# A change to a kernel

A Trainium2 kernel in raw Bass. Each change is traced through the code before it is run; then its result is given, and at the end why.

## The inputs

From the reference program:

~~~python
D_MODEL = 2048
BATCH = 1
SEQ = 256
DEPTH = 1
N_MEM = 256
D_MIX = D_MODEL
RET_WIDTH = D_MIX // 2
LRU_WIDTH = D_MIX - RET_WIDTH
RET_HEADS = 4
RET_HEAD_DIM = RET_WIDTH // RET_HEADS
RET_CHUNK = 128
ROPE_BASE = 10000.0
LRU_BLOCKS = 8
LRU_BLOCK_DIM = LRU_WIDTH // LRU_BLOCKS
LRU_CONV = 4
LRU_C = 8.0
XA_HEADS = 4
XA_HEAD_DIM = D_MODEL // XA_HEADS
D_FF = 5632
FFN_CONV = 3
EPS = 1e-6
IN_COLS = 4 * RET_WIDTH + 2 * LRU_WIDTH
kernel_name = 'hymba_retention_rglru_block'
~~~

The reference program's inputs, by name, type and shape:

~~~text
x: float32 [1, 256, 2048]
mem: float32 [1, 256, 2048]
positions: int32 [1, 256]
norm1_g: float32 [1, 2048]
w_in: float32 [1, 2048, 6144]
ret_g: float32 [1, 1024]
rg_conv_w: float32 [1, 4, 1024]
rg_conv_b: float32 [1, 1024]
rg_wa: float32 [1, 8, 128, 128]
rg_ba: float32 [1, 8, 128]
rg_wx: float32 [1, 8, 128, 128]
rg_bx: float32 [1, 8, 128]
rg_lambda: float32 [1, 1024]
w_out: float32 [1, 2048, 2048]
norm2_g: float32 [1, 2048]
norm_mem_g: float32 [1, 2048]
xa_wq: float32 [1, 2048, 2048]
xa_wk: float32 [1, 2048, 2048]
xa_wv: float32 [1, 2048, 2048]
xa_wo: float32 [1, 2048, 2048]
norm3_g: float32 [1, 2048]
ffn_w_up: float32 [1, 2048, 11264]
ffn_conv_w: float32 [1, 3, 11264]
ffn_conv_b: float32 [1, 11264]
ffn_w_down: float32 [1, 5632, 2048]
final_g: float32 [2048]
~~~

## The kernel

This version passes the check below. Parts that the changes do not touch are left out, as marked.

~~~python
from contextlib import ExitStack
import numpy as np
import concourse.bass as bass
from concourse import mybir
F32 = mybir.dt.float32
F32R = mybir.dt.float32r
I32 = mybir.dt.int32
ALU = mybir.AluOpType
ACT = mybir.ActivationFunctionType
AX_X = mybir.AxisListType.X
ds = bass.ds
P = 128
D = 2048
T = 256
TT = T // P
KT = D // P
# ... lines 17 to 22 left out
FF = 5632
EPS = 1e-6
NF = FF // P
GF = 4
NG = NF // GF
# ... lines 28 to 34 left out
C_Q = C_OP + 16
C_XO = C_Q + KT
C_F = C_XO + 16
NC = C_F + 2 * NF + NF
W_YU, W_H, W_Q = 0, 16, 40
# ... lines 40 to 45 stand in the diff
O_RETG = 4 * KT
O_CW = O_RETG + R // P
O_CB = O_CW + 4 * LB
O_BA, O_BX, O_LAM = O_CB + LB, O_CB + 2 * LB, O_CB + 3 * LB
O_INV = O_LAM + LB
O_FC = O_INV + 1
NCOL = O_FC + 4 * 2 * NF
class Chain:
    def __init__(self, eng, sem):
        self.eng, self.sem, self.base, self.n, self.reg, self.per = eng, sem, 0, 0, 0, 0
    def value(self):
        return self.reg * self.per + (self.base + self.n)
    def link(self, ins):
        ins.then_inc(self.sem, 1)
        self.n += 1
        self.eng.wait_ge(self.sem, self.value())
    def mark(self, ins):
        ins.then_inc(self.sem, 1)
        self.n += 1
    def wait(self):
        self.eng.wait_ge(self.sem, self.value())
# ... lines 67 to 73 left out
def build(nc, stream, cols, xin, memin, xt_in, memt_in, first_in, pos, gates, decay, ident_in, gfin_in, out):
    with ExitStack() as ctx:
        def sb(name, shape, dt=F32):
            return ctx.enter_context(nc.sbuf_tensor(name, shape, dt))
        def sem(name):
            return ctx.enter_context(nc.semaphore(name))
# ... lines 80 to 82 left out
        xT = sb("xT", [P, KT, 2, T], F32R)
        with ExitStack() as lent:
            lent.enter_context(nc.sbuf_tensor("mix_low", [P, 12, 2, T], F32))
# ... lines 86 to 88 left out
        kT = sb("kT", [P, KT, T])
# ... lines 90 to 97 left out
        tmp = sb("tmp", [P, 7, T])
        ssum = sb("ssum", [P, TT, 8])
        rcol = sb("rcol", [P, 5, TT])
        sm_ = sb("sm_", [P, 8, TT])
# ... lines 102 to 104 left out
        with ExitStack() as early:
            gel, dmask, scrg, scr, vbuf = (early.enter_context(nc.sbuf_tensor(n, shape, F32)) for n, shape in (
# ... lines 107 to 109 left out
        p_head = sb("p_head", [P, 2, 2, T], F32R)
        sb("scr_high", [P, 2, T])
        v_heads = sb("v_heads", [P, 2, TT, XD], F32R)
        mem_rows = [b[:].rearrange("p a b -> p (a b)") for b in (vbuf, gel)]
        lru_t = xres[:, 0, :].rearrange("p (n t) -> p n t", n=LB)
# ... lines 115 to 120 stand in the diff
        first_mem = hl[:].rearrange("p a b -> p (a b)")[:, :KT + T]
        km_rows = vbuf[:, 0, :].rearrange("p (t c) -> p t c", t=TT)
        km_blocks = vbuf[:, 1, :].rearrange("p (q j t b) -> p q j t b", q=4, j=4, t=TT)
        zout = vm
        Q_BANKS = (4, 0, 4, 2)
        rows_of = kT[:, 0:4, :].rearrange("p (t h) c -> p t (h c)", t=TT)
        blocks = kT[:, 4:8, :].rearrange("p q (j t b) -> p q j t b", j=4, t=TT)
        turned = [kT[:, 8 + 4 * i:12 + 4 * i, :] for i in range(2)]
# ... lines 129 to 131 left out
        raw_landed = [sem(f"raw_landed{i}") for i in range(4)]
        hi_done, lo_done, panels_used = sem("hi_done"), sem("lo_done"), sem("panels_used")
        hl_copied = sem("hl_copied")
        half_landed = [sem(f"half_landed{i}") for i in range(2)]
        half_hi, half_lo = sem("half_hi"), sem("half_lo")
        par_in, ident_in_s, pos_in, mask_in, fpar_in = (sem(n) for n in ("par_in", "id_in", "pos_in", "mask_in", "fpar_in"))
        mem_in = [sem(f"mem_in{i}") for i in range(len(MEM_PIECES))]
        mem_rows_in, x_rows_in, halves_set = sem("mem_rows_in"), sem("x_rows_in"), sem("halves_set")
        ones_set = sem("ones_set")
        chain_v, chain_a = sem("chain_v"), sem("chain_a")
        mt_hi, mt_lo = sem("mt_hi"), sem("mt_lo")
        ss_done, ms_ready, rt_ready, diag_ready, row_done, row_read = (
            sem(n) for n in ("ss_done", "ms_ready", "rt_ready", "diag_ready", "row_done", "row_read"))
        x_in, xt_hi, xt_lo = sem("x_in"), sem("xt_hi"), sem("xt_lo")
        km_kept, km_turned, km_moved = sem("km_kept"), sem("km_turned"), sem("km_moved")
        gw_in, un_ready, uc0_done, uc_ready, yn_ready, gates_done, i_ready = (
            sem(n) for n in ("gw_in", "un_ready", "uc0_done", "uc_ready", "yn_ready", "gates_done", "i_ready"))
        trig_r, trig_s, lam_e0, lam_e1 = sem("trig_r"), sem("trig_s"), sem("lam_e0"), sem("lam_e1")
        lru_s, lru_h, lru_hi, lru_lo = sem("lru_s"), sem("lru_h"), sem("lru_hi"), sem("lru_lo")
        qk_ready, s_done, sm_ready, r_done, ssr_done, msr_ready, rtr_ready, rn_ready = (
            sem(n) for n in ("qk_ready", "s_done", "sm_ready", "r_done", "ssr_done", "msr_ready", "rtr_ready", "rn_ready"))
        t_done, ret_o, ret_hi, ret_lo, g_ready, sg_done = (
            sem(n) for n in ("t_done", "ret_o", "ret_hi", "ret_lo", "g_ready", "sg_done"))
        xres_in, gfin_sem = sem("xres_in"), sem("gfin_in")
        stage_ready, stage_squared, stage_turned, stage_moved, nt_tr, nt_hi, nt_lo, tok_scale = (
            sem(n) for n in ("stage_ready", "stage_squared", "stage_turned", "stage_moved", "nt_tr", "nt_hi", "nt_lo", "tok_scale"))
        qT_ready, sc_done, nb_ready, p_ready, pn_ready, pt_done, pT_ready, v_ready, pv_done, ot_hi, ot_lo = (
            sem(n) for n in ("qT_ready", "sc_done", "nb_ready", "p_ready", "pn_ready", "pt_done", "pT_ready", "v_ready",
                             "pv_done", "ot_hi", "ot_lo"))
        q_kept, q_turned, q_moved_act, q_moved_dve = (
# ... lines 162 to 167 stand in the diff
        fin_prod, fin_added, fin_rms, out_sem = sem("fin_prod"), sem("fin_added"), sem("fin_rms"), sem("out_sem")
        out_ready = [sem("out_ready_dve"), sem("out_ready_act")]
        def f32(ap):
            return ap.bitcast(F32)
        def stage(g, tt):
            return xres[:, tt, (g % 4) * CG:(g % 4 + 1) * CG]
# ... lines 174 to 179 stand in the diff
            return bank.rearrange("p (a b) -> p a b", a=2)
        block = ctx.enter_context(nc.Block())
        @block.sync
        def _(sp):
            def load_mem(r):
                k0, k1 = MEM_PIECES[r]
                sp.dma_start(kT[:, k0:k1, :], memt_in[:, k0:k1, :]).then_inc(mem_in[r], 16)
# ... lines 187 to 220 left out
        def _(pe):
# ... lines 222 to 241 left out
            def wide(m, pr, lhs, kts, banks, start, stop, mid=None, before=None):
                for s in range(2):
                    if not before:
                        pe.wait_ge(lo_done, 4 * m + (2 * pr + s + 1))
                    for k in range(2):
                        kt = kts[2 * s + k]
                        if before:
                            before(kt, s, k)
                        w = slice(k * CG, (k + 1) * CG)
                        hi, lo = whi[:, 2 * pr + s, w], wlo[:, 2 * pr + s, w]
                        first, end = start and s + k == 0, stop and s + k == 2
                        for tt in range(TT):
                            x_hi = lhs[:, kt, 0, tt * P:(tt + 1) * P]
                            x_lo = lhs[:, kt, 1, tt * P:(tt + 1) * P]
                            o = ps[:, banks + tt, :]
                            mm(o, x_hi, hi, first, False)
                            mm(o, x_hi, lo, False, False)
                            last = mm(o, x_lo, hi, False, end)
                    last.then_inc(panels_used, 1)
                    if s == 0 and mid:
                        mid()
# ... lines 263 to 267 left out
            def norm_tr(g):
                pe.wait_ge(stage_ready, 2 * g + 2)
                for j in range(4):
                    if j % 2 == 0:
                        pe.wait_ge(nt_lo, 4 * g - 2 + j // 2 * 2)
                    bank = bankA if j < 2 else bankB
                    for tt in range(TT):
                        last = nc.tensor.transpose(bank[:, (j % 2) * T + tt * P:(j % 2) * T + (tt + 1) * P],
                                                   stage(g, tt)[:, j * P:(j + 1) * P], ident[:])
                    if j % 2:
                        last.then_inc(nt_tr, 1)
# ... lines 279 to 305 left out
            for n in range(2, 16):
                g, kp = VM_ORDER[n % 8]
# ... lines 308 to 365 left out
            for half in range(2):
                for n, (g, kp) in enumerate(WIDE_ORDER):
                    k0 = (8, 12, 0, 4)[kp]
                    if half == 0 and n == 1:
                        ret_tr(RH)
                    if half == 0:
                        if kp < 2:
                            pe.wait_ge(lru_lo, 4 * kp + 4)
                        else:
                            pe.wait_ge(ret_lo, 4 * (kp - 1))
                    mid = (lambda: norm_tr(2)) if n == 7 and half else None
# ... lines 377 to 405 left out
            for h in range(XH):
                for n in range(4):
                    mid = None
                    if h == 0:
                        pe.wait_ge(nt_lo, 4 * n + 4)
                        mid = (lambda: norm_tr(3)) if n == 0 else None
                    elif n == 0 and h > 1:
                        mid = lambda: attend(h - 1)
                    elif n > 1:
                        mid = lambda: (scores, probs_tr)[n - 2](h)
                    wide(C_Q // 2 + 2 * h + n // 2, n % 2, xT, range(4 * n, 4 * n + 4), Q_BANKS[h], n == 0, n == 3, mid)
            for half in range(2):
                for n, (g, kp) in enumerate(WIDE_ORDER):
                    if half == 0:
                        pe.wait_ge(ot_lo, 2 * kp + 2)
                    mid = None
                    if half == 0 and n == 0:
# ... lines 423 to 444 stand in the diff
                up_wide(m, 1)
                down(m + 4, g)
            for m in (NC // 2 - 14, NC // 2 - 10):
                up_wide(m, 0)
                up_wide(m, 1)
            down(NC // 2 - 6, NG - 2)
            down(NC // 2 - 4, NG - 1, GF)
# ... lines 452 to 465 left out
        def _(act):
            ch = Chain(act, chain_a)
            A = nc.scalar.activation
            def split(m, pr, s):
                act.wait_ge(raw_landed[2 * pr + s], 16 * m + 32)
                act.wait_ge(panels_used, 4 * m + (2 * pr + s + 1))
                A(whi[:, 2 * pr + s, :], raw[:, 2 * pr + s, :], ACT.Copy).then_inc(hi_done, 1)
            def step(m, pr, do0=None, do1=None, do2=None):
                act.wait_ge(panels_used, 4 * m + (2 * pr + 2))
                if do0:
                    do0()
                split(m, pr, 0)
                if do1:
                    do1()
                split(m, pr, 1)
                if do2:
                    do2()
            def copy_hl(pr):
                A(hl[:, pr, :], ps[:, 4 + pr, T:], ACT.Copy).then_inc(hl_copied, 1)
            def sqrt_ms(n):
                act.wait_ge(ms_ready, n + 1)
                A(sm_[:, 1, :], sm_[:, 0, :], ACT.Sqrt).then_inc(rt_ready, 1)
            def hi_tiles(src, dst, gain, f0, s):
                for j in range(2):
                    A(dst[:, f0 + j, 0, :], src[:, j, :], ACT.Copy,
                      scale=par[:, ds(f0 + (gain + j), 1)]).then_inc(s, 1)
# ... lines 492 to 495 left out
            def mem_hi(r):
                act.wait_ge(mem_in[r], 16)
                for f in range(*MEM_PIECES[r]):
                    A(mixT[:, f, 0, :], mem_tile(f), ACT.Copy, scale=first_mem[:, f:f + 1]).then_inc(mt_hi, 1)
            def first_half(s, half):
                act.wait_ge((half_landed, raw_landed)[half][s], 16)
                w = slice(half * CG, (half + 1) * CG)
                A(whi[:, s, w], raw[:, s, w], ACT.Copy).then_inc((half_hi, hi_done)[half], 1)
            def first(s):
                act.wait_ge(raw_landed[s], 16)
                A(whi[:, s, :], raw[:, s, :], ACT.Copy).then_inc(hi_done, 1)
# ... lines 507 to 520 left out
            def squares_done(n):
                A(sm_[:, 2, :], ssum[:, :, 0], ACT.Copy).then_inc(ss_done, 1)
# ... lines 523 to 526 left out
            def load_mem(r):
                k0, k1 = MEM_PIECES[r]
                act.dma_start(kT[:, k0:k1, :], memt_in[:, k0:k1, :]).then_inc(mem_in[r], 16)
# ... lines 530 to 601 left out
            act.dma_start(dmask[:], decay).then_inc(mask_in, 16)
            def lru_root(n):
                if not isinstance(n, int) or n > 0:
                    act.wait_ge(lru_h, n)
                A(tmp[:, 4, :], lru_t[:, n, :], ACT.Sqrt, scale=-1.0).then_inc(lru_s, 1)
            def lru_part(n):
                act.wait_ge(lru_h, n + 1)
                A(mixT[:, LB + n, 0, :], tmp[:, 5, :], ACT.Copy).then_inc(lru_hi, 1)
# ... lines 610 to 620 left out
            def ret_parts(h1):
                act.wait_ge(ret_o, 2 * h1)
                for e in range(2):
                    A(mixT[:, 2 * (h1 - 1) + e, 0, :], scr[:, 6 + e, :], ACT.Copy).then_inc(ret_hi, 1)
            def ret_squares(h):
                act.wait_ge(r_done, h + 1)
                for it in range(TT):
                    if it:
                        act.wait_ge(ssr_done, 2 * h + 1)
                    A(tmp[:, 6, :], bankB[:, it * RD:(it + 1) * RD], ACT.Square,
                      accum_out=sm_[:, 4, it:it + 1]).then_inc(ssr_done, 1)
            def ret_root(h):
                act.wait_ge(msr_ready, h + 1)
                A(sm_[:, 6, :], sm_[:, 5, :], ACT.Sqrt).then_inc(rtr_ready, 1)
# ... lines 635 to 645 left out
            def stage_squares(g):
                act.wait_ge(stage_ready, 2 * g + 2)
                for tt in range(TT):
                    if g + tt:
                        act.wait_ge(stage_squared, 2 * g + tt)
                    A(junk[:], stage(g, tt), ACT.Square, accum_out=ssum[:, tt, g % 4:g % 4 + 1]).then_inc(stage_squared, 1)
# ... lines 652 to 656 left out
            def move_stage(g, *parts):
                i = 2 * (g // 4) + g % 2
                act.wait_ge(stage_turned, 2 * i + 2)
                for i in parts:
                    for q in range(4):
                        A(st_turned[g % 2][q * 32:(q + 1) * 32].rearrange("p j (t i b) -> p j t i b", t=TT, i=4)[:, :, :, i, :],
                          st_blocks[i * 32:(i + 1) * 32, q], ACT.Copy).then_inc(stage_moved, 1)
# ... lines 664 to 669 stand in the diff
                    step(m + n // 2, n % 2, extra0.get(n), extra.get(n), extra2.get(n))
                step(m + 3, 0, None, None, lambda: stage_squares(g0))
                step(m + 3, 1, None, None, lambda: stage_squares(g1))
                step(m + 4, 0, None, lambda: move_stage(g0, 0), lambda: move_stage(g0, 1))
                step(m + 4, 1, None, lambda: move_stage(g0, 2), lambda: move_stage(g0, 3))
                step(m + 5, 0, None, lambda: [turned_hi(g0, gain, b) for b in range(2)], lambda: move_stage(g1, 0))
# ... lines 676 to 681 stand in the diff
            def exps(h):
                act.wait_ge(nb_ready, h + 1)
                for tt in range(TT):
                    A(scr[:, tt, :], bankA[:, tt * T:(tt + 1) * T], ACT.Exp, scale=sm_[:, 4, tt:tt + 1],
                      bias=sm_[:, 6, tt:tt + 1], accum_out=sm_[:, 7, tt:tt + 1]).then_inc(p_ready, 1)
            def take_values(h1):
                A(v_heads[:, 0], vm[:, :, ds(XD * h1 - XD, XD)], ACT.Copy).then_inc(v_hi_done, 1)
            def probs_hi(h1):
                act.wait_ge(pt_done, h1)
                A(p_head[:, 0], two(bankB), ACT.Copy).then_inc(p_hi_done, 1)
            def keys_hi(h):
                A(k_head[:, 0], kT[:, ds(4 * h, 4), :], ACT.Copy).then_inc(k_hi_done, 1)
            def keep_query(h):
                for tt in range(TT):
                    A(q_rows[:, tt, :], ps[:, Q_BANKS[h] + tt, :], ACT.Copy).then_inc(q_kept, 1)
            def move_query(h, i):
                act.wait_ge(q_turned, 2 * h + 2)
                for q in range(4):
                    A(*q_move(i, q), ACT.Copy).then_inc(q_moved_act, 1)
            def query_hi(h):
                act.wait_ge(q_moved_act, 8 * h + 8)
                act.wait_ge(q_moved_dve, 8 * h + 8)
                A(q_hi[:], tmp[:, 0:4, :], ACT.Copy).then_inc(q_hi_done, 1)
            def out_parts(h1):
                act.wait_ge(pv_done, h1)
                for b in range(2):
                    A(mixT[:, ds(4 * h1 + (2 * b - 4), 2), 0, :], two((bankA, bankB)[b]), ACT.Copy).then_inc(ot_hi, 1)
# ... lines 709 to 725 left out
            def keep_rows(half):
                for tt in range(TT):
                    A(rows_of[:, tt, :], ps[:, 4 + 2 * half + tt, :], ACT.Copy,
                      scale=rcol[:, 3, tt:tt + 1]).then_inc(rows_kept, 1)
            def move_blocks(g, half, i):
                act.wait_ge(blocks_turned, 4 * g + (2 * half + 2))
                for q in range(4):
                    A(turned[half][q * 32:(q + 1) * 32].rearrange("p j (t i b) -> p j t i b", t=TT, i=4)[:, :, :, i, :],
                      blocks[i * 32:(i + 1) * 32, q], ACT.Copy).then_inc(blocks_moved, 1)
            def set_taps(g, half, k0):
                act.wait_ge(blocks_moved, 32 * g + (16 * half + 16))
                for k in (k0, k0 + 1):
                    c = 4 * (8 * g + (2 * k + half)) + O_FC
                    A(conv[half][:, k, :], turned[half][:, k, :], ACT.Identity, scale=par[:, ds(c + 2, 1)],
                      bias=par[:, ds(c + 3, 1)]).then_inc(tap_set, 1)
            def silu4(g):
                act.wait_ge(gate_taps, 4 * g + 4)
                A(conv[0], conv[0], ACT.Silu).then_inc(gate_silu, 1)
# ... lines 744 to 754 stand in the diff
                else:
                    at(0, None, None, (lambda: hidden_hi(g - 1)) if short else None)
                    at(1)
                    at(2)
                at(3, lambda: keep_rows(0))
                at(4, None, lambda: move_blocks(g, 0, 0), lambda: move_blocks(g, 0, 1))
                at(5, (lambda: hidden_hi(g - 1, k0)) if full else None,
                   lambda: move_blocks(g, 0, 2), lambda: move_blocks(g, 0, 3))
                at(6, lambda: set_taps(g, 0, 0), lambda: set_taps(g, 0, 2))
                at(7, lambda: keep_rows(1))
                if downs:
                    at(8, None, lambda: move_blocks(g, 1, 0), lambda: move_blocks(g, 1, 1))
                    at(9, None, lambda: move_blocks(g, 1, 2), lambda: move_blocks(g, 1, 3))
# ... lines 768 to 776 stand in the diff
            ffn_pass(NC // 2 - 10, NG - 1, "full", True, GF)
            for n in range(NCG):
                step(NC // 2 - 4 + n // 2, n % 2, None, None, None if n else lambda: hidden_hi(NG - 1, 2 * GF))
            def squares(n, tt, done):
                act.wait_ge(fin_added, 2 * NCG * (NG - 1) + done + 1)
                if done:
                    act.wait_ge(ss_done, 2 + done)
                A(junk[:], xres[:, tt, n * CG:(n + 1) * CG], ACT.Square,
                  accum_out=ssum[:, tt, n:n + 1]).then_inc(ss_done, 1)
# ... lines 786 to 788 left out
            for tt in range(TT):
# ... lines 790 to 792 left out
                A(sm_[:, 1, tt:tt + 1], sm_[:, 0, tt:tt + 1], ACT.Sqrt).then_inc(rt_ready, 1)
                act.wait_ge(fin_rms, tt + 1)
                for n in (3, 1):
                    z = zout[:, tt, n * CG:(n + 1) * CG]
                    A(z, z, ACT.Copy, scale=rcol[:, 4, tt:tt + 1]).then_inc(out_ready[1], 1)
        @block.vector
        def _(dve):
# ... lines 800 to 805 left out
            def step(m, pr, do0=None, do1=None, do2=None):
                dve.wait_ge(panels_used, 4 * m + (2 * pr + 2))
                if do0:
                    do0()
                split(m, pr, 0)
                if do1:
                    do1()
                split(m, pr, 1)
                if do2:
                    do2()
# ... lines 816 to 818 left out
            def lo_tiles(src, dst, gain, f0, s):
                for j in range(2):
                    V.scalar_tensor_tensor(out=dst[:, f0 + j, 1, :], in0=src[:, j, :],
                                           scalar=par[:, ds(f0 + (gain + j), 1)], in1=f32(dst[:, f0 + j, 0, :]),
                                           op0=ALU.mult, op1=ALU.subtract).then_inc(s, 1)
            def mean_of(src):
                V.tensor_scalar(sm_[:, 0, :], src, 1.0 / D, EPS, ALU.mult, ALU.add).then_inc(ms_ready, 1)
            def inv_root(n):
                dve.wait_ge(rt_ready, n + 1)
# ... lines 828 to 841 left out
            def first_half(s, half):
                dve.wait_ge((half_hi, hi_done)[half], s + 1)
                w = slice(half * CG, (half + 1) * CG)
                ins = V.tensor_tensor(wlo[:, s, w], raw[:, s, w], f32(whi[:, s, w]), ALU.subtract)
                ins.then_inc((half_lo, lo_done)[half], 1)
            def first(s):
# ... lines 848 to 965 left out
            def rotate(d):
# ... lines 967 to 972 left out
                V.tensor_tensor(scr[:, d + 1, :], scr[:, d + 1, :], p2, ALU.add).then_inc(qk_ready, 1)
# ... lines 974 to 977 left out
            def lru_scan(n):
# ... lines 979 to 982 left out
                V.tensor_tensor(tmp[:, 5, :], lru_t[:, n, :], gel[:, n, :], ALU.mult).then_inc(lru_h, 1)
            def lru_split(n):
                dve.wait_ge(lru_hi, n + 1)
                V.tensor_tensor(mixT[:, LB + n, 1, :], tmp[:, 5, :], f32(mixT[:, LB + n, 0, :]), ALU.subtract).then_inc(lru_lo, 1)
# ... lines 987 to 991 left out
            for n in range(8):
                do0 = (lambda: v_out(n - 6)) if n >= 6 else None
# ... lines 994 to 997 left out
            def mask_scores(h):
                dve.wait_ge(s_done, h + 1)
                s0 = scr[:, 4:6, :].rearrange("p a b -> p (a b)")
                V.tensor_tensor(s0[:, :T], bankA[:, :T], dmask[:, h, :], ALU.mult).then_inc(sm_ready, 1)
                V.tensor_tensor(s0[:, T:T + P], bankA[:, T:T + P], dmask[:, h, :P], ALU.mult).then_inc(sm_ready, 1)
            def ret_mean(h):
                dve.wait_ge(ssr_done, 2 * h + 2)
                V.tensor_scalar(sm_[:, 5, :], sm_[:, 4, :], 1.0 / RD, EPS, ALU.mult, ALU.add).then_inc(msr_ready, 1)
# ... lines 1006 to 1026 left out
            def gate_in(h, e, w, pr):
                ch.link(narrow_sum(w, pr, tmp[:, e, :]))
                V.tensor_tensor(scrg[:, e, :], tmp[:, e, :], row[:], ALU.mult).then_inc(g_ready, 1)
# ... lines 1030 to 1048 left out
            def add_stage(g):
                for tt in range(TT):
                    V.tensor_tensor(stage(g, tt), ps[:, 2 * (g % 2) + tt, :], stage(g, tt), ALU.add).then_inc(stage_ready, 1)
            def norm_lo(g, gain):
                for b in range(2):
                    dve.wait_ge(nt_hi, 4 * g + 2 * b + 2)
                    lo_tiles(two((bankA, bankB)[b]), xT, gain, (4 * g + 2 * b) % KT, nt_lo)
            def turn_stage(g):
                i = 2 * (g // 4) + g % 2
                dve.wait_ge(stage_ready, 2 * g + 2)
                if i:
                    dve.wait_ge(stage_moved, 16 * i)
                for tt in range(TT):
                    V.transpose(st_blocks.rearrange("p q j t b -> p t j q b")[:, tt], stage(g, tt)).then_inc(stage_turned, 1)
# ... lines 1063 to 1068 stand in the diff
                    step(m + n // 2, n % 2, extra0.get(n), extra1.get(n), extra2.get(n))
                step(m + 3, 0, lambda: add_stage(g0), None, lambda: turn_stage(g0))
                step(m + 3, 1, lambda: add_stage(g1))
                step(m + 4, 0)
                step(m + 4, 1)
                step(m + 5, 0, None, lambda: turn_stage(g1), lambda: [turned_lo(g0, gain, b) for b in range(2)])
# ... lines 1075 to 1080 stand in the diff
                dve.wait_ge(xres_in, 16)
            def rms_of_stage(n):
                dve.wait_ge(stage_squared, 8 * (n - 1))
                ch.link(V.tensor_reduce(sm_[:, 3, :], ssum[:, :, 0:4], AX_X, ALU.add))
                mean_of(sm_[:, 3, :])
# ... lines 1086 to 1091 left out
            def softmax_max(h):
                dve.wait_ge(sc_done, h + 1)
                ch.link(V.tensor_reduce(sm_[:, 2, :], two(bankA), AX_X, ALU.max))
                V.tensor_tensor(sm_[:, 6, :], sm_[:, 2, :], sm_[:, 5, :], ALU.mult).then_inc(nb_ready, 1)
            def softmax_norm(h):
                dve.wait_ge(p_ready, 2 * h + 2)
                ch.link(V.reciprocal(sm_[:, 3, :], sm_[:, 7, :]))
                for tt in range(TT):
                    V.tensor_scalar(scr[:, tt, :], scr[:, tt, :], sm_[:, 3, tt:tt + 1], None, ALU.mult).then_inc(pn_ready, 1)
# ... lines 1101 to 1126 left out
            def query_lo(h):
                dve.wait_ge(q_hi_done, h + 1)
                V.tensor_tensor(q_lo[:], tmp[:, 0:4, :], f32(q_hi[:]), ALU.subtract).then_inc(qT_ready, 1)
# ... lines 1130 to 1134 left out
                m = C_Q // 2 + 2 * h
                step(m, 0, None, (lambda: out_and_query(h)) if h else q_scale)
                step(m, 1, None, (lambda: values_lo(h)) if h else None, (lambda: softmax_max(h - 1)) if h else lambda: keys_lo(0))
                step(m + 1, 0, (lambda: softmax_norm(h - 1)) if h else None, (lambda: keys_lo(h)) if h else None)
                step(m + 1, 1, (lambda: probs_lo(h)) if h else None, lambda: turn_query(h), lambda: [move_query(h, i) for i in (2, 3)])
# ... lines 1140 to 1150 stand in the diff
                    V.transpose(blocks.rearrange("p q j t b -> p t j q b")[:, tt],
                                rows_of[:, tt, :]).then_inc(blocks_turned, 1)
            def taps4(g, half, k):
                dve.wait_ge(tap_set, 8 * g + (4 * half + k + 1))
                for tap in (1, 0):
                    sh = 2 - tap
                    ins = V.scalar_tensor_tensor(out=conv[half][:, k, sh:], in0=turned[half][:, k, :T - sh],
                                                 scalar=par[:, ds(4 * (8 * g + (2 * k + half)) + (O_FC + tap), 1)],
                                                 in1=conv[half][:, k, sh:], op0=ALU.mult, op1=ALU.add)
                    if tap or half:
                        ch.link(ins)
                if not half:
                    ins.then_inc(gate_taps, 1)
            def hidden(g):
                dve.wait_ge(gate_silu, g + 1)
                V.tensor_tensor(conv[1], conv[0], conv[1], ALU.mult).then_inc(hid4_ready, 1)
            def hidden_lo(g, k0=0):
# ... lines 1168 to 1179 stand in the diff
                    at(4, None, lambda: hidden(g - 1))
                    at(5, None, None, lambda: hidden_lo(g - 1, k0))
                else:
                    at(2)
                    at(3, None, lambda: turn(g, 0))
                    at(4)
                    at(5)
                at(6, None, lambda: taps4(g, 0, 0), lambda: taps4(g, 0, 1))
                at(7, None, lambda: turn(g, 1), lambda: taps4(g, 0, 2))
                if downs:
                    at(8, lambda: add_down(0), lambda: taps4(g, 0, 3))
                    at(9, lambda: add_down(1))
                    at(10, lambda: add_down(2), lambda: taps4(g, 1, 0), lambda: taps4(g, 1, 1))
                    at(11, lambda: add_down(3), lambda: taps4(g, 1, 2), lambda: taps4(g, 1, 3))
            def add_down(n):
# ... lines 1195 to 1202 stand in the diff
                ffn_pass(C_F // 2 - 2 + 6 * g, g, "short")
            ch.leave(NG - 2)
            ffn_pass(NC // 2 - 14, NG - 2, "short", False)
            ffn_pass(NC // 2 - 10, NG - 1, "full", True, GF)
            for n in range(NCG):
                step(NC // 2 - 4 + n // 2, n % 2, lambda: add_down(n),
                     (lambda: hidden(NG - 1), lambda: hidden_lo(NG - 1, 2 * GF), None, None)[n])
            dve.wait_ge(gfin_sem, 16)
            def times_gain(cg, tiles, done):
                dve.wait_ge(fin_added, 2 * NCG * (NG - 1) + done)
# ... lines 1213 to 1218 left out
            for tt in range(TT):
                for n in (2, 3):
                    dve.wait_ge(fin_prod, 2 * tt + n - 1)
                    x = xres[:, tt, n * CG:(n + 1) * CG]
                    V.tensor_tensor(x, ps[:, 2 * (n % 2) + tt, :], x, ALU.add).then_inc(fin_added, 1)
# ... lines 1224 to 1226 left out
                V.tensor_scalar(sm_[:, 0, tt:tt + 1], sm_[:, 3, tt:tt + 1], 1.0 / D, EPS,
                                ALU.mult, ALU.add).then_inc(ms_ready, 1)
                dve.wait_ge(rt_ready, 5 + tt)
                V.reciprocal(rcol[:, 4, tt:tt + 1], sm_[:, 1, tt:tt + 1]).then_inc(fin_rms, 1)
# ... lines 1231 to 1236 left out
def two_pi_parts():
    rest, parts = 2 * np.pi, []
# ... lines 1239 to 1259 left out
def wide_stream(w, parts=(0, 1, 2, 3), order=WIDE_ORDER):
# ... lines 1261 to 1264 left out
def weight_stream(a):
    w_in = a["w_in"][0]
    q, k, v, g, u, y = (w_in[:, i * R:(i + 1) * R] for i in range(6))
    q, k, g, u, y = (narrow_chunks(w) for w in (q, k, g, u, y))
    yu = np.stack([u, y], 1).reshape(16, P, D)
    heads = np.concatenate([w[2 * h:2 * h + 2] for h in range(RH) for w in (q, k, g)])
    gate, up = (wide_chunks(a["ffn_w_up"][0][:, i * FF:(i + 1) * FF]) for i in range(2))
# ... lines 1272 to 1278 stand in the diff
    s = np.concatenate(parts)
    assert s.shape[0] == NC
    return np.ascontiguousarray(s.reshape(NC, P, 2, PAN).transpose(0, 2, 1, 3)).reshape(2 * NC, P, PAN)
def param_columns(a):
    def tiles(v):
        return v.reshape(-1, P).T
# ... lines 1285 to 1287 left out
    parts = [tiles(a["norm_mem_g"]), tiles(a["norm1_g"]), tiles(a["norm2_g"]), tiles(a["norm3_g"]), tiles(a["ret_g"]),
# ... lines 1289 to 1315 left out
~~~

## The check

Each version is built for the chip and then run in the instruction-level simulator with its race detector on. The run must end, and the outputs must be finite and agree with the reference within bounds. A version can fail by a data race, a semaphore race, a deadlock, NaN or inf, wrong values, a read of memory that it has not written, or a refusal by the build. The simulator fills memory that was never written with NaN and refuses most reads of bytes that still belong to an earlier tile. The race detector takes semaphore waits and drains, with what follows from them, as order. Queue order serves between TensorE's matmuls and transposes, except in the row-tile case below; on another engine it does not order a compute instruction's write after an earlier compute instruction's read, whatever the distance. It also counts as data races, when nothing orders them, two engines on one PSUM bank and 32-partition quadrant, reads included; two matmuls from different row tiles of one tiling mode into one bank and quadrant; and two Pool instructions in which different Q7 cores both read or both write the same 16 partitions, the cores being counted from each operand's start partition. A wait on an engine's compute instruction covers its earlier compute instructions. Most reads of SBUF or PSUM bytes last written under another tensor's name are refused, padding included.

## Change 1, to the kernel above

~~~diff
--- before.py
+++ after.py
@@ -40,6 +40,7 @@
 PAN = 1024
 WIDE_ORDER = ((0, 0), (0, 1), (0, 2), (1, 0), (1, 1), (1, 2), (0, 3), (1, 3))
 VM_ORDER = ((0, 0), (1, 0), (0, 1), (1, 1), (0, 2), (1, 2), (0, 3), (1, 3))
+FIRST_UP = ((0, 0), (0, 1), (1, 0), (1, 1), (0, 2), (0, 3), (1, 2), (1, 3))
 WARM = 9
 MEM_PIECES = ((0, 1), (1, 2), (2, 4), (4, 8), (8, 12), (12, 16))
 O_GM, O_G1, O_G2, O_G3 = 0, KT, 2 * KT, 3 * KT
@@ -115,6 +116,7 @@
         lru_gx = xres[:, 1, :].rearrange("p (n t) -> p n t", n=LB)
         st_blocks = dmask[:].rearrange("p q (j t b) -> p q j t b", j=4, t=TT)
         st_turned = scrg[:], scr[:, 0:4, :]
+        late_blocks = [b.rearrange("p q (j t b) -> p q j t b", j=4, t=TT) for b in (dmask[:], tmp[:, 0:4, :])]
         gfin = gel[:].rearrange("p a b -> p (a b)")
         gw = dmask[:, 0, :]
         xstage = [scr[:, 4 * i:4 * i + 2, :] for i in range(2)]
@@ -162,6 +164,7 @@
             sem(n) for n in ("q_kept", "q_turned", "q_moved_act", "q_moved_dve"))
         q_hi_done, k_hi_done, k_ready, p_hi_done, v_hi_done = (
             sem(n) for n in ("q_hi_done", "k_hi_done", "k_ready", "p_hi_done", "v_hi_done"))
+        late_turned, late_act, late_dve = sem("late_turned"), sem("late_act"), sem("late_dve")
         rows_kept, blocks_turned, blocks_moved, tap_set, gate_taps, gate_silu, hid4_ready, hid4_hi, down_ready = (
             sem(n) for n in ("rows_kept", "blocks_turned", "blocks_moved", "tap_set", "gate_taps", "gate_silu",
                              "hid4_ready", "hid4_hi", "down_ready"))
@@ -174,6 +177,12 @@
         def q_move(i, q):
             return (tmp[q * 32:(q + 1) * 32, 0:4, :].rearrange("p j (t i b) -> p j t i b", t=TT, i=4)[:, :, :, i, :],
                     q_blocks[i * 32:(i + 1) * 32, q])
+        def late_move(i, b, q):
+            return (st_turned[i][q * 32:(q + 1) * 32].rearrange("p j (t i b) -> p j t i b", t=TT, i=4)[:, :, :, b, :],
+                    late_blocks[i][b * 32:(b + 1) * 32, q])
+        def turn_block_move(half, q):
+            return (turned[half][q * 32:(q + 1) * 32].rearrange("p j (t i b) -> p j t i b", t=TT, i=4)[:, :, :, 3, :],
+                    blocks[3 * 32:4 * 32, q])
         def mem_tile(f):
             return kT[:, f, :] if f else first_mem[:, KT:]
         def two(bank):
@@ -423,22 +432,20 @@
                         mid = lambda: attend(XH - 1)
                     elif half == 0 and 2 <= n < 5:
                         mid = lambda: (scores, probs_tr, attend)[n - 2](XH)
-                    elif n == 7 and half:
-                        mid = lambda: norm_tr(6)
                     wide(C_XO // 2 + 4 * half + n // 2, n % 2, mixT, range(4 * kp, 4 * kp + 4), 2 * g, kp == 0, kp == 3, mid)
-            def up_wide(m, half, first=False):
+            def up_wide(m, half):
                 for kp in range(4):
                     n = 4 * half + kp
-                    if first:
-                        pe.wait_ge(nt_lo, KT + 4 * kp + 4)
-                    wide(m + n // 2, n % 2, xT, range(4 * kp, 4 * kp + 4), 4 + 2 * half, kp == 0, kp == 3,
-                         (lambda: norm_tr(7)) if first and kp == 0 else None)
+                    wide(m + n // 2, n % 2, xT, range(4 * kp, 4 * kp + 4), 4 + 2 * half, kp == 0, kp == 3)
+            def up_first(m):
+                for n, (half, kp) in enumerate(FIRST_UP):
+                    pe.wait_ge(nt_lo, KT + 4 * kp + 4)
+                    wide(m + n // 2, n % 2, xT, range(4 * kp, 4 * kp + 4), 4 + 2 * half, kp == 0, kp == 3)
             def down(m, g, k0=0, groups=NCG):
                 pe.wait_ge(down_ready, g)
                 for n in range(groups):
                     wide(m + n // 2, n % 2, mixT, range(k0, k0 + GF), 2 * (n % 2), True, True)
-            up_wide(C_F // 2, 0, True)
-            up_wide(C_F // 2, 1)
+            up_first(C_F // 2)
             with pe.Fori(1, NG - 2) as g:
                 m = C_F // 2 - 2 + 6 * g
                 up_wide(m, 0)
@@ -664,6 +671,16 @@
             def turned_hi(g, gain, b):
                 act.wait_ge(stage_moved, 16 * (2 * (g // 4) + g % 2) + 16)
                 hi_tiles(st_turned[g % 2][:, 2 * b:2 * b + 2, :], xT, gain, (4 * g + 2 * b) % KT, nt_hi)
+            def move_late(i, *parts):
+                act.wait_ge(late_turned, 2 * i + 2)
+                act.wait_ge(nt_lo, KT + 4 * i + 4)
+                for b in parts:
+                    for q in range(4):
+                        A(*late_move(i, b, q), ACT.Copy).then_inc(late_act, 1)
+            def late_hi(i, b):
+                act.wait_ge(late_act, 8 * i + 8)
+                act.wait_ge(late_dve, 8 * i + 8)
+                hi_tiles(st_turned[i][:, 2 * b:2 * b + 2, :], xT, O_G3, 8 + 4 * i + 2 * b, nt_hi)
             def wide_norm(c0, g0, gain, extra, extra2={}, extra0={}):
                 m, g1 = c0 // 2, g0 + 1
                 for n in range(6):
@@ -676,6 +693,10 @@
                 step(m + 5, 1, None, lambda: move_stage(g1, 1), lambda: move_stage(g1, 2))
                 step(m + 6, 0, None, lambda: move_stage(g1, 3), lambda: turned_hi(g1, gain, 0))
                 step(m + 6, 1, None, lambda: turned_hi(g1, gain, 1))
+                if g0:
+                    step(m + 7, 0, None, None, lambda: stage_squares(g0 + 2))
+                    step(m + 7, 1, None, lambda: move_late(0, 0), lambda: move_late(0, 1))
+                    return
                 step(m + 7, 0, None, lambda: norm_hi(g0 + 2, gain), lambda: stage_squares(g0 + 2))
                 step(m + 7, 1, None, lambda: norm_hi(g0 + 3, gain), lambda: (stage_squares(g0 + 3), sqrt_ms(2 + g0 // 4)))
             wide_norm(C_OP, 0, O_G2, {0: lambda: silus(RH)}, {0: lambda: ret_parts(RH)})
@@ -744,11 +765,15 @@
             def hidden_hi(g, k0=0):
                 act.wait_ge(hid4_ready, g + 1)
                 A(mixT[:, k0:k0 + GF, 0, :], conv[1], ACT.Copy).then_inc(hid4_hi, 1)
-            def ffn_pass(m, g, tail=None, downs=True, k0=0):
+            def ffn_pass(m, g, tail=None, downs=True, k0=0, late=None):
                 def at(n, do0=None, do1=None, do2=None):
                     step(m + n // 2, n % 2, do0, do1, do2)
                 full, short = tail == "full", tail == "short"
-                if full:
+                if late:
+                    at(0, late, lambda: move_blocks(g - 1, 1, 0))
+                    at(1, None, lambda: move_blocks(g - 1, 1, 1), lambda: move_blocks(g - 1, 1, 2))
+                    at(2, lambda: set_taps(g - 1, 1, 0), lambda: set_taps(g - 1, 1, 2), lambda: silu4(g - 1))
+                elif full:
                     at(0, None, lambda: move_blocks(g - 1, 1, 0), lambda: move_blocks(g - 1, 1, 1))
                     at(1, None, lambda: move_blocks(g - 1, 1, 2), lambda: move_blocks(g - 1, 1, 3))
                     at(2, lambda: set_taps(g - 1, 1, 0), lambda: set_taps(g - 1, 1, 2), lambda: silu4(g - 1))
@@ -768,9 +793,25 @@
                     at(10, lambda: set_taps(g, 1, 0), lambda: set_taps(g, 1, 2), lambda: silu4(g))
                     at(11)
             act.wait_ge(fpar_in, 16)
-            act.wait_ge(tok_scale, 1)
-            ffn_pass(C_F // 2, 0, None, False)
-            ffn_pass(C_F // 2 + 4, 1, "full")
+            def move_first(i):
+                act.wait_ge(blocks_turned, 2)
+                for q in range(4):
+                    A(turned[0][q * 32:(q + 1) * 32].rearrange("p j (t i b) -> p j t i b", t=TT, i=4)[:, :, :, i, :],
+                      blocks[i * 32:(i + 1) * 32, q], ACT.Copy).then_inc(blocks_moved, 1)
+            def first_pass(m):
+                def at(n, do0=None, do1=None, do2=None):
+                    step(m + n // 2, n % 2, do0, do1, do2)
+                at(0, None, lambda: late_hi(0, 0), lambda: (late_hi(0, 1), stage_squares(7)))
+                at(1, None, lambda: move_late(1, 0), lambda: move_late(1, 1))
+                at(2, None, lambda: late_hi(1, 0), lambda: late_hi(1, 1))
+                at(3, None, lambda: sqrt_ms(3))
+                at(4)
+                act.wait_ge(tok_scale, 1)
+                at(5, None, lambda: keep_rows(0))
+                at(6, None, lambda: move_first(0), lambda: move_first(1))
+                at(7, lambda: move_first(2), lambda: keep_rows(1))
+            first_pass(C_F // 2)
+            ffn_pass(C_F // 2 + 4, 1, "full", True, 0, lambda: (set_taps(0, 0, 0), set_taps(0, 0, 2)))
             with act.Fori(2, NG - 2) as g:
                 ffn_pass(C_F // 2 - 2 + 6 * g, g, "short")
             ffn_pass(NC // 2 - 14, NG - 2, "short", False)
@@ -1063,6 +1104,18 @@
             def turned_lo(g, gain, b):
                 dve.wait_ge(nt_hi, 4 * g + 2 * b + 2)
                 lo_tiles(st_turned[g % 2][:, 2 * b:2 * b + 2, :], xT, gain, (4 * g + 2 * b) % KT, nt_lo)
+            def turn_late(i):
+                dve.wait_ge(stage_ready, 2 * (6 + i) + 2)
+                dve.wait_ge(stage_moved, 64)
+                for tt in range(TT):
+                    V.transpose(late_blocks[i].rearrange("p q j t b -> p t j q b")[:, tt], stage(6 + i, tt)).then_inc(late_turned, 1)
+            def move_late(i, b):
+                dve.wait_ge(late_turned, 2 * i + 2)
+                for q in range(4):
+                    V.tensor_copy(*late_move(i, b, q)).then_inc(late_dve, 1)
+            def late_lo(i, b):
+                dve.wait_ge(nt_hi, KT + 8 + 4 * i + 2 * b + 2)
+                lo_tiles(st_turned[i][:, 2 * b:2 * b + 2, :], xT, O_G3, 8 + 4 * i + 2 * b, nt_lo)
             def wide_norm(c0, g0, gain, extra1, extra2, extra0={}):
                 m, g1 = c0 // 2, g0 + 1
                 for n in range(6):
@@ -1075,6 +1128,10 @@
                 step(m + 5, 1)
                 step(m + 6, 0)
                 step(m + 6, 1, None, lambda: turned_lo(g1, gain, 0), lambda: turned_lo(g1, gain, 1))
+                if g0:
+                    step(m + 7, 0, lambda: add_stage(6), None, lambda: turn_late(0))
+                    step(m + 7, 1, lambda: add_stage(7), lambda: move_late(0, 2), lambda: move_late(0, 3))
+                    return
                 step(m + 7, 0, lambda: add_stage(g0 + 2), lambda: norm_lo(g0 + 2, gain))
                 step(m + 7, 1, lambda: add_stage(g0 + 3), lambda: norm_lo(g0 + 3, gain))
             def wait_xres():
@@ -1140,11 +1197,13 @@
             wide_norm(C_XO, 4, O_G3, {0: lambda: out_and_query(XH), 1: lambda: values_lo(XH)},
                       {1: lambda: softmax_max(XH - 1)}, {2: lambda: softmax_norm(XH - 1), 3: lambda: probs_lo(XH),
                        4: lambda: out_split(XH)})
-            dve.wait_ge(stage_squared, 16)
-            ch.link(V.tensor_reduce(sm_[:, 3, :], ssum[:, :, 0:4], AX_X, ALU.add))
-            mean_of(sm_[:, 3, :])
-            dve.wait_ge(rt_ready, 4)
-            V.reciprocal(rcol[:, 3, :], sm_[:, 1, :]).then_inc(tok_scale, 1)
+            def token_mean():
+                dve.wait_ge(stage_squared, 16)
+                ch.link(V.tensor_reduce(sm_[:, 3, :], ssum[:, :, 0:4], AX_X, ALU.add))
+                mean_of(sm_[:, 3, :])
+            def token_scale():
+                dve.wait_ge(rt_ready, 4)
+                V.reciprocal(rcol[:, 3, :], sm_[:, 1, :]).then_inc(tok_scale, 1)
             def turn(g, half):
                 dve.wait_ge(rows_kept, 4 * g + (2 * half + 2))
                 for tt in range(TT):
@@ -1168,12 +1227,16 @@
                 dve.wait_ge(hid4_hi, g + 1)
                 V.tensor_tensor(mixT[:, k0:k0 + GF, 1, :], conv[1], f32(mixT[:, k0:k0 + GF, 0, :]),
                                 ALU.subtract).then_inc(down_ready, 1)
-            def ffn_pass(m, g, tail=None, downs=True, k0=0):
+            def ffn_pass(m, g, tail=None, downs=True, k0=0, late=None):
                 def at(n, do0=None, do1=None, do2=None):
                     step(m + n // 2, n % 2, do0, do1, do2)
                 full, short = tail == "full", tail == "short"
-                at(0, None, (lambda: taps4(g - 1, 0, 3)) if full else (lambda: hidden(g - 1)) if short else None)
-                at(1, None, (lambda: hidden_lo(g - 1)) if short else None)
+                if late:
+                    at(0, None, late[0], late[1])
+                    at(1, lambda: move_first(1), late[2], lambda: taps4(g - 1, 0, 3))
+                else:
+                    at(0, None, (lambda: taps4(g - 1, 0, 3)) if full else (lambda: hidden(g - 1)) if short else None)
+                    at(1, None, (lambda: hidden_lo(g - 1)) if short else None)
                 if full:
                     at(2, None, lambda: taps4(g - 1, 1, 0), lambda: taps4(g - 1, 1, 1))
                     at(3, lambda: taps4(g - 1, 1, 2), lambda: turn(g, 0), lambda: taps4(g - 1, 1, 3))
@@ -1195,8 +1258,23 @@
                 for tt in range(TT):
                     x = xres[:, tt, n * CG:(n + 1) * CG]
                     V.tensor_tensor(x, ps[:, 2 * (n % 2) + tt, :], x, ALU.add).then_inc(fin_added, 1)
-            ffn_pass(C_F // 2, 0, None, False)
-            ffn_pass(C_F // 2 + 4, 1, "full")
+            def move_first(half):
+                dve.wait_ge(blocks_turned, 2 * half + 2)
+                for q in range(4):
+                    V.tensor_copy(*turn_block_move(half, q)).then_inc(blocks_moved, 1)
+            def first_pass(m):
+                def at(n, do0=None, do1=None, do2=None):
+                    step(m + n // 2, n % 2, do0, do1, do2)
+                at(0, None, lambda: turn_late(1), lambda: [late_lo(0, b) for b in range(2)])
+                at(1, None, lambda: move_late(1, 2), lambda: move_late(1, 3))
+                at(2, token_mean, None, lambda: [late_lo(1, b) for b in range(2)])
+                at(3)
+                at(4, token_scale)
+                at(5, None, lambda: turn(0, 0))
+                at(6, None, lambda: move_first(0))
+                at(7, None, lambda: turn(0, 1))
+            first_pass(C_F // 2)
+            ffn_pass(C_F // 2 + 4, 1, "full", True, 0, [lambda: taps4(0, 0, 0), lambda: taps4(0, 0, 1), lambda: taps4(0, 0, 2)])
             ch.enter(0, 12, 2)
             with dve.Fori(2, NG - 2) as g:
                 ch.reg = g
@@ -1272,7 +1350,8 @@
     down = wide_chunks(a["ffn_w_down"][0])
     ffn = []
     for n in range(NG):
-        ffn += [gate[:, n], up[:, n]] + ([down[n - 1]] if 0 < n < NG - 2 else [])
+        ups = np.stack([gate[:, n], up[:, n]])
+        ffn += [np.stack([ups[i] for i in FIRST_UP]) if n == 0 else ups.reshape(8, P, D)] + ([down[n - 1]] if 0 < n < NG - 2 else [])
     ffn += [down[n] for n in range(NG - 3, NG)]
     parts = [wide_stream(a["xa_wv"][0], order=VM_ORDER), wide_chunks(a["xa_wk"][0]).swapaxes(0, 1).reshape(16, P, D), yu, wide_stream(v), heads,
              wide_stream(a["w_out"][0], (2, 3, 0, 1)), wide_chunks(a["xa_wq"][0]).swapaxes(0, 1).reshape(16, P, D), wide_stream(a["xa_wo"][0])] + ffn
~~~

### Trace

1. Hunks in order.
- `FIRST_UP`: order of eight (half, kp) panels.
- `late_blocks`: views of `dmask` and `tmp[:, 0:4]`.
- Three new semaphores: `late_turned`, `late_act`, `late_dve`.
- `late_move` maps `late_blocks` to `st_turned`; `turn_block_move` maps `blocks[96:128]` to `turned[half]`.
- PE: `norm_tr(6)` and `norm_tr(7)` removed; `up_first` writes banks 4 to 7 and waits on `nt_lo`.
- ACT: `move_late`, `late_hi`, new tail of `wide_norm`, `late` branch, `move_first`, `first_pass`.
- DVE: `turn_late`, `move_late`, `late_lo`, new tail, `token_mean`, `token_scale`, `late` branch, `move_first` (increments `blocks_moved`), `first_pass`.
- Host: group 0 weights reordered by `FIRST_UP`.

2. What a step orders. ACT `split(m, pr, s)` waits `panels_used >= 4m+2pr+s+1` and refills the slot for `wide(m+1, pr)`, which waits `lo_done >= 4(m+1)+2pr+s+1`. With panels numbered n, step n waits for wide n, and wide n waits for the DVE splits of step n-2. The panel chain therefore puts step n after DVE step n-2, and not after step n-1. DVE's `split` body is left out.

3. Weights and accumulation. `ups[i]` for `i` in `FIRST_UP` gives (gate or up, kp), as PE consumes them. Half 0 runs at n = 0, 1, 4, 5 into banks 4 and 5. Half 1 runs at n = 2, 3, 6, 7 into banks 6 and 7. The Trainium skill, PSUM — Partial Sum Buffer, states that a first matmul clears the bits of its own bank only. The interleaved groups share no bank, so neither loses its sum.

4. Counts of `nt_hi` and `nt_lo`. The first norm leaves 16, g=4 gives 20 and g=5 gives 24. `late_lo(i, b)` waits 26, 28, 30, 32 and writes tiles 8, 10, 12, 14 in pairs. PE waits 20, 24, 20, 24, 28, 32, 28, 32. The value 28 comes in DVE `at(0)` and 32 in DVE `at(2)`, ahead of wides 4 and 5. The waits that left with `norm_tr` guarded transposes that are gone too.

5. Late buffers: is each written under its name, and ordered?
- `turn_late(0)` writes `dmask` after `stage_moved >= 64` (ACT's last read) and `stage_ready >= 14`.
- ACT `move_late(0)` overwrites `scrg` after `nt_lo >= 20`. That covers `turned_lo(4)` and, through `nt_hi`, `turned_hi(4)`. For i=1 the wait is 24, guarding `scr[:, 0:4]`.
- DVE `move_late` waits `late_turned >= 2i+2`, its own later instruction, which covers its earlier `turned_lo` reads.
- Parts 0, 1 (ACT) and 2, 3 (DVE) fill disjoint columns. `late_hi` waits for 8i+8 on both counters, each incremented by one engine.
- `tmp[:, 0:4]` was last read for the queries, many panels earlier; both transposes write all of it before `late_turned` reaches 4.
- The DVE copies take one SBUF input of 32 partitions starting at a multiple of 32. One input cannot form the two-quadrant pair of inputs that the hang begins with, and no printed DVE instruction takes two SBUF inputs starting in different quadrants.

6. Can the first pass block for ever? `token_mean` at DVE `at(2)` needs `stage_squared >= 16`, given by `stage_squares(7)` in ACT `at(0)`. `sqrt_ms(3)` in ACT `at(3)` needs `ms_ready >= 4` from that mean. `token_scale` in DVE `at(4)` needs `rt_ready >= 4`. ACT's `tok_scale` wait sits after its own `at(4)`, and DVE reaches `token_scale` before any step-4 split. `late_hi(1, ·)` needs `late_dve >= 16` from DVE `at(1)`. Every wait points backwards, so no cycle forms.

7. PSUM reads. `keep_rows(0)` in `at(5)` follows wide 5, the last into banks 4 and 5, while PE works in banks 6 and 7. Wide 8 rewrites bank 4 after DVE's step-6 split, which subtracts the `whi` that ACT writes after `keep_rows(0)`. `keep_rows(1)` follows wide 7. `add_stage(6)` and `add_stage(7)` still read banks 0 to 3 at the same steps as before.

8. `blocks_moved` now has two writers. Can the wait for 16 be met by other increments? ACT `move_first(0..2)` gives 12 and DVE `move_first(0)` gives 4. ACT's next increments come after `set_taps` in its queue. DVE `move_first(1)` comes after `taps4(0, 0, 0)`, which waits `tap_set >= 1`, posted only past the wait for 16. The wait for 32 takes 12 from ACT and 4 from DVE, and group 1's moves stand behind it on ACT. Both counts are unambiguous. The calls to `taps4` are the same in number, so `ch.enter(0, 12, 2)` sees the same link count.

9. `rows_of`. `keep_rows(1)` overwrites what `turn(0, 0)` read; ACT has passed `blocks_turned >= 2` in `move_first`, which closes it.

10. `blocks`, half 0 to half 1. `turn(0, 1)` in DVE `at(7)` rewrites all of `blocks`; its only wait is `dve.wait_ge(rows_kept, 4 * g + (2 * half + 2))`, that is 4. ACT's reads in `move_first(0..2)` precede `keep_rows(1)` on ACT, so they are covered. The new reader is DVE itself: `at(6, None, lambda: move_first(0))` reads `blocks[96:128, q]` for q = 0 to 3. What orders the transpose's write after those reads?
- `panels_used` at step 7 reaches back to DVE step 5 only (step 2).
- `rows_kept >= 4`: before `keep_rows(1)` ACT waited on `panels_used` (wide 7, so DVE step 5), `blocks_turned >= 2` (DVE step 5) and `raw_landed`. ACT first waits on `blocks_moved` in `set_taps(0, 0, 0)`, after `keep_rows(1)`.
- No `ch.link` and no wait on `blocks_moved` is printed between the two on DVE.
- The SP loads are left out. The slot behind ACT's step-7 `raw_landed` wait was last split in step 5, before the read.

Only queue order remains, and the check does not accept it for a write after a read on DVE. This is an unordered write after read on `kT[96:128, 4:8, :]`.

11. The same pattern for half 1. DVE `move_first(1)` reads `blocks`, and `turn(1, 0)` rewrites it at `at(3)`. Here `set_taps(0, 1, 0)` waits `blocks_moved >= 32` before `keep_rows(0)` posts `rows_kept` = 6, so this pair is ordered.

12. Weighing. Space grows by three semaphores only, and the counts, banks and weight order agree. The one fault found is in step 10: DVE's copies out of `blocks[96:128]` and the transpose of `turn(0, 1)` over them have no semaphore between them. It lies in the program order and so should be met on every schedule. No earlier fault shows in the printed lines. The forecast is a data race in the first FFN pass.

Verdict before the run: it fails with a data race (chance of passing: 10 in 100).

### Result

The version failed with a data race.

~~~text
RaceCondition: Single-core race (core 0)
WRITE(kT) without proper synchronization with prior op READ(kT) which is DVE instruction #801, but this WRITE is only synchronized with DVE instructions through #799.
Prior Instruction I-8658 : DVE TensorCopy wait:S[blocks_turned]>=2 out=[dt.float32@kT_set+2144:[[4096, 32], [128, 8], [1, 32]]] in=[dt.float32@kT_set+394240:[[4096, 32], [1, 256]]]  update:S[blocks_moved]++1
Current Instruction I-8668 : DVE StreamTranspose wait:S[rows_kept]>=4 out=[dt.float32@kT_set+1024:[[4096, 128], [64, 4], [256, 4], [1, 32]]] in=[dt.float32@kT_set:[[4096, 128], [1, 512]]]  update:S[blocks_turned]++1
~~~

## Trying a fix

Step 10 of the trace found this fault: DVE copy I-8658 (#801) of `move_first(0)` reads `blocks[96:128]`, and transpose I-8668 of `turn(0, 1)` overwrites it, synchronized only through #799. A repair needs a DVE wait for `blocks_moved` 16 before that transpose: 12 from ACT, four from DVE.

~~~diff
--- before.py
+++ after.py
@@ -1273,5 +1273,5 @@
                 at(5, None, lambda: turn(0, 0))
                 at(6, None, lambda: move_first(0))
-                at(7, None, lambda: turn(0, 1))
+                at(7, None, lambda: (dve.wait_ge(blocks_moved, 16), turn(0, 1)))
             first_pass(C_F // 2)
             ffn_pass(C_F // 2 + 4, 1, "full", True, 0, [lambda: taps4(0, 0, 0), lambda: taps4(0, 0, 1), lambda: taps4(0, 0, 2)])
~~~

Count 16 needs all twelve ACT copies and all four DVE copies, so every reader of half 0 has finished. ACT issues its twelve before `keep_rows(1)`, so no cycle forms. ACT's thirteenth increment waits for `blocks_turned` 4, which this transpose posts, and `move_first(1)` follows the wait on DVE; nothing else can fill the count. The half 1 pair is already ordered. The remaining risk is a hidden fault involving left-out lines, such as the buffers behind `conv`. Chance of passing: 87 in 100.

The patched version passed the check.

The run confirms that the wait for 16 closes the reported race and that no second fault shows in the simulator; it says nothing of a chip, where the patched version was not run. The patch cures the fault. It gives up only the freedom of the transpose to follow DVE's four copies without a wait, since `rows_kept` 4 already covered ACT's twelve. The split of the moves between ACT and DVE stays. The try says that a repair needs this DVE wait, which is too strict: a drain on DVE between the copies and the transpose, or an ACT wait for `blocks_moved` 16 ahead of `keep_rows(1)`, should give the same order (neither was run).

## Why change 1 failed

The deciding rule is the check's: off TensorE, queue order does not order a compute instruction's write after an earlier compute instruction's read. Before the change ACT alone moved data out of `blocks`, ahead of `keep_rows` in its queue, so DVE's `rows_kept` wait covered those reads. The change gives part 3 to DVE, and no count that ACT posts by then includes those copies.

Likely only the checker objects (not run). In the model of the Trainium skill, VectorE: DVE Perf Modes, an instruction whose SBUF input starts in another quadrant than the last SBUF read is held until earlier Vector instructions finish. The copies read from partition 96. The next DVE instruction is the left-out `split`, which likely reads from partition 0 and so would be held, and the transpose stands behind it in the queue. No vendor document backs that model.

The trace in hindsight. Step 10 decided it: it named the pair in the message and tested the printed waits between the two. Steps 2 and 7 rested on DVE's left-out `split`, step 10 on the left-out SP loads, and step 5 in part on left-out query code. The message settles step 10's doubt: neither the loads nor `split` carry an order up to the copies. The patched version leaves the lines of steps 3 to 9 as they were, and the simulator found no fault there. It also leaves the pair of step 11 without an added wait, and the run passed, as that step held.

To carry over. When part of a buffer's reads moves onto the non-TensorE engine that next overwrites the buffer, check that a semaphore wait or a drain ahead of the overwrite covers those reads. A wait that covered them only through the other engine's queue no longer does.
